# A change to a kernel

A Trainium2 kernel in Tile for eight cores. Each change is traced through the code before it is run; then its result is given, and at the end why.

## The inputs

From the reference program:

~~~python
D_MODEL = 1024
BATCH = 1
SEQ = 1024
DEPTH = 1
EPS = 1e-5
D_SSD = D_MODEL
SSD_HEAD_DIM = 64
SSD_HEADS = D_SSD // SSD_HEAD_DIM
SSD_GROUPS = 2
SSD_HEADS_PER_GROUP = SSD_HEADS // SSD_GROUPS
SSD_STATE = 128
CONV_WIDTH = 4
CHUNK = 128
D_XBC = D_SSD + 2 * SSD_GROUPS * SSD_STATE
D_ATTN = D_MODEL
ATTN_HEADS = 8
ATTN_QK_DIM = 64
ATTN_V_DIM = D_ATTN // ATTN_HEADS
D_QK = ATTN_HEADS * 2 * ATTN_QK_DIM
Q_BLOCK = 128
D_MIX = D_SSD + D_ATTN
SPLITS = [D_SSD,
          D_SSD + D_XBC,
          D_SSD + D_XBC + SSD_HEADS,
          D_SSD + D_XBC + SSD_HEADS + D_QK,
          D_SSD + D_XBC + SSD_HEADS + 2 * D_QK,
          D_SSD + D_XBC + SSD_HEADS + 2 * D_QK + D_ATTN]
D_IN_PROJ = SPLITS[-1] + D_ATTN
kernel_name = 'hybrid_ssd_diffattn_block'
_drawn_inputs = setup_float32
def setup_float32(seed: int = 0) -> dict:
    key = jax.random.key(0)
    ks = jax.random.split(key, 18)
    f32 = jnp.float32
    x = jax.random.normal(ks[0], (BATCH, SEQ, D_MODEL), f32)
    norm_gain = 1.0 + 0.02 * jax.random.normal(ks[1], (DEPTH, D_MODEL), f32)
    w_in = jax.random.normal(ks[2], (DEPTH, D_MODEL, D_IN_PROJ), f32) * D_MODEL ** -0.5
    conv_w = jax.random.normal(ks[3], (DEPTH, CONV_WIDTH, D_XBC), f32) * CONV_WIDTH ** -0.5
    conv_b = 0.02 * jax.random.normal(ks[4], (DEPTH, D_XBC), f32)
    u = jax.random.uniform(ks[5], (DEPTH, SSD_HEADS), f32)
    dt0 = jnp.exp(u * (math.log(0.1) - math.log(0.001)) + math.log(0.001))
    dt_bias = dt0 + jnp.log(-jnp.expm1(-dt0))
    a_log = jnp.log(jax.random.uniform(ks[6], (DEPTH, SSD_HEADS), f32, 1.0, 16.0))
    d_skip = 1.0 + 0.1 * jax.random.normal(ks[7], (DEPTH, SSD_HEADS), f32)
    ssd_norm_gain = 1.0 + 0.02 * jax.random.normal(ks[8], (DEPTH, D_SSD), f32)
    lambda_q1 = 0.1 * jax.random.normal(ks[9], (DEPTH, ATTN_QK_DIM), f32)
    lambda_k1 = 0.1 * jax.random.normal(ks[10], (DEPTH, ATTN_QK_DIM), f32)
    lambda_q2 = 0.1 * jax.random.normal(ks[11], (DEPTH, ATTN_QK_DIM), f32)
    lambda_k2 = 0.1 * jax.random.normal(ks[12], (DEPTH, ATTN_QK_DIM), f32)
    subln_gain = 1.0 + 0.02 * jax.random.normal(ks[13], (DEPTH, ATTN_V_DIM), f32)
    w_out = jax.random.normal(ks[14], (DEPTH, D_MIX, D_MODEL), f32) * D_MIX ** -0.5
    final_norm_gain = 1.0 + 0.02 * jax.random.normal(ks[15], (D_MODEL,), f32)
    return {'x': x, 'norm_gain': norm_gain, 'w_in': w_in, 'conv_w': conv_w,
            'conv_b': conv_b, 'dt_bias': dt_bias, 'a_log': a_log, 'd_skip': d_skip,
            'ssd_norm_gain': ssd_norm_gain, 'lambda_q1': lambda_q1,
            'lambda_k1': lambda_k1, 'lambda_q2': lambda_q2, 'lambda_k2': lambda_k2,
            'subln_gain': subln_gain, 'w_out': w_out, 'final_norm_gain': final_norm_gain}
def setup_float32(seed=0):
    import zlib
    import numpy as np
    out = dict(_drawn_inputs(seed))
    spreads = {}
    factors = {'conv_b': 3.783,
     'ssd_norm_gain': 21.381,
     'lambda_q1': 35.295,
     'lambda_k1': 51.372,
     'lambda_k2': 29.048,
     'subln_gain': 39.536,
     'final_norm_gain': 8.181,
     'lambda_q2': 8.0}
    for name, (base, spread) in spreads.items():
        noise = np.random.default_rng([zlib.crc32(name.encode()), seed]).standard_normal(out[name].shape)
        drawn = base * np.exp(spread * noise) if base else spread * noise
        out[name] = __import__('jax').numpy.asarray(drawn.astype(out[name].dtype))
    for name, factor in factors.items():
        out[name] = (out[name] * factor).astype(out[name].dtype)
    return out
def setup_inputs():
    return {k: jnp.asarray(v).astype(jnp.bfloat16) for k, v in setup_float32(0).items()}
~~~

## The kernel

This version passes the check below.

~~~python
import ml_dtypes
import numpy as np
import concourse.bass as bass
from concourse import mybir
F32 = mybir.dt.float32
BF16 = mybir.dt.bfloat16
ALU = mybir.AluOpType
ACTF = mybir.ActivationFunctionType
PE = mybir.EngineType.PE
DVE = mybir.EngineType.DVE
ACT = mybir.EngineType.Activation
POOL = mybir.EngineType.Pool
NOSYNC = mybir.DependencyInfo(mybir.DependencyClass.NoSync, mybir.DependencyReason.DATA)
SYNC = mybir.DependencyInfo(mybir.DependencyClass.Sync, mybir.DependencyReason.DATA)
SHARD8 = ("core_a", "core_b", "hbm")
EPS = 1e-5
LAMBDA_INIT = 0.2
P = 128
HALF = 512
NEG = -1.0e30
OSC = 2.0 ** -8
OMAX = 1.6e18
OOVF = 3.4028235e38 * OSC * OSC
def input_shard_spec():
    return {
        "dt_bias": (None, SHARD8),
        "a_log": (None, SHARD8),
        "d_skip": (None, SHARD8),
    }
ORDER = """
d d d d d d a0 a0 a0 a0 a2 a2 a0 d d d d a2 a2 a3 a3 d d d a3 a3 a1 a1 a0 a0 a2 d d a0 a0 a1 a1 d d
t a0 d d a3 d d a2 a2 s0 s0 s0 s0 a7 a7 a2 a2 a1 s0 s0 s0 s0 a5 a5 a0 d d a4 a4 d d a3 a3 a4 a4 a1
a1 a4 a4 a5 a5 a2 s0 s0 s0 s0 s0 a0 a0 d d a5 a5 a4 a1 a1 a6 a6 a1 a6 a6 d d a5 d d a3 a3 s0 s0 a1
a6 a6 a6 d d d d a4 a4 a4 a4 a3 s0 s0 a5 a5 a5 a5 s1 s1 s1 s1 a3 a4 a4 a1 a1 a2 a7 a7 p0 a4 d d s1
s1 s1 s1 a2 a2 s1 s1 s1 s1 s1 a4 a3 a3 a5 a5 o0 o0 o0 a7 a7 a5 a4 a4 s1 s1 a7 a6 a6 a6 a6 o0 o0 a5
f0 f0 s1 s1 a5 a5 f0 f0 p1 a7 a7 a7 a7 a7 a7 o1 o1 o1 a7 o1 o1 a6 a6 a6 a7 a6 f1 f1 o2 o2 o2 a6 a6
a7 a7 f1 f1 o2 o2 f2 f2 f2 f2
"""
def _tables():
    i = np.arange(P)
    ident = np.eye(P, dtype=np.float32)
    triu = (i[:, None] <= i[None, :]).astype(np.float32)
    pat64 = (i[:, None] % 64 == i[None, :] % 64).astype(np.float32) / 1024.0
    pat32 = (i[:, None] % 32 == i[None, :] % 32).astype(np.float32) / 1024.0
    small = np.concatenate([ident, triu], axis=1).astype(ml_dtypes.bfloat16)
    pats = np.concatenate([pat64, pat32], axis=1)
    bias = (8.0 * 2.0 ** -(np.arange(8) + 1.0)).astype(np.float32)[:, None]
    mask = np.ones((8, 6), np.float32)
    mask[0, 0:3] = 0.0
    return small, pats, bias, mask
def kernel(tc, ins, outs):
    nc = tc.nc
    out = outs[0]
    x, w_in, w_out = ins["x"], ins["w_in"], ins["w_out"]
    small_np, pats_np, bias_np, mask_np = _tables()
    small_t = nc.inline_tensor(small_np, name="tbl_small")
    pats_t = nc.inline_tensor(pats_np, name="tbl_pats")
    bias_t = nc.inline_tensor(bias_np, name="tbl_bias")
    mask_t = nc.inline_tensor(mask_np, name="tbl_mask")
    pid = nc.partition_id()
    from contextlib import ExitStack
    with ExitStack() as es:
        const = es.enter_context(tc.sbuf_pool(name="const", bufs=1))
        work = es.enter_context(tc.sbuf_pool(name="work", bufs=2))
        psA = es.enter_context(tc.psum_pool(name="psA", bufs=2))
        psD = es.enter_context(tc.psum_pool(name="psD", bufs=2))
        psS = es.enter_context(tc.psum_pool(name="psS", bufs=2))
        psW = es.enter_context(tc.psum_pool(name="psW", bufs=2))
        es.enter_context(tc.manual_schedule(engines={PE, DVE, ACT, POOL, mybir.EngineType.SP}))
        def act(out_, in_, func, **kw):
            return nc.scalar.activation(out_, in_, func, **kw)
        def gated(inst, after):
            tc.add_manual_dep(inst.ins, after.ins.name, SYNC, reason="bandwidth order")
            return inst
        def chain(prev, cur):
            return cur
        def bc(ap, shape):
            return ap.to_broadcast(shape)
        def silu_tanh(out_, z, t):
            nc.vector.scalar_tensor_tensor(out_, t, 1.0, z, ALU.add, ALU.mult)
        wsec = {}
        def wtile(name, n):
            t = const.tile([P, 8, n], BF16, name=f"w_{name}")
            wsec[name] = t
            return t
        def wload(eng, dst, off, k0=0, k1=8):
            return eng.dma_start(out=dst, in_=w_in[0, k0 * P:k1 * P, off].rearrange("(k p) n -> p k n", p=P))
        w_bc = wtile("bc", 512)
        w4 = const.tile([P, 4, 8, 128], BF16, name="w4")
        w_q, w_k, w_xs, w_zs = (w4[:, i, :, :] for i in range(4))
        wn = wtile("n", 258)
        kT = [const.tile([P, HALF], BF16, name=f"kT{i}") for i in range(2)]
        vN = [const.tile([P, 4, P], BF16, name=f"vN{i}") for i in range(2)]
        snd_bc = const.tile([P, 8, 2, 2, 64], BF16, name="snd_bc")
        rcv_bc = const.tile([P, 2, 2, 8, 64], BF16, name="rcv_bc")
        rcv_s = [const.tile([P, 8, 64], BF16, name=f"rcv_s{i}") for i in range(2)]
        snd_s = [const.tile([P, 8, 64], BF16, name=f"snd_s{i}") for i in range(2)]
        PIECES = [(0, 64), (512, 32), (768, 32)]
        snd_a = [const.tile([P, 8, n], BF16, name=f"snd_a{i}") for i, (_, n) in enumerate(PIECES)]
        rcv_a = [const.tile([P, 8, n], BF16, name=f"rcv_a{i}") for i, (_, n) in enumerate(PIECES)]
        snd_o = [const.tile([P, n * 8], BF16, name=f"snd_o{i}") for i, (_, n) in enumerate(PIECES)]
        rcv_o = [w_bc] + [w4[:, 2 * i:2 * i + 2, :, :].rearrange("p a k n -> p (a k n)").rearrange("p (r f) -> p r f", r=8) for i in range(2)]
        st = const.tile([P, 2, P], F32, name="st")
        stb = const.tile([P, 9, P], BF16, name="stb")
        xT = [const.tile([P, 8, 8, 64], BF16, name=f"xT{i}") for i in range(2)]
        xsR = [const.tile([P, 3 + HALF], BF16, name=f"xsR{i}") for i in range(2)]
        D = [dict() for _ in range(2)]
        shared = [t[:] for t in xT + [rcv_bc] + rcv_s + rcv_a + rcv_o[:1]] + rcv_o[1:]
        cc = es.enter_context(tc.collective(replica_groups=[list(range(8))], shared_outs=shared, sems=11))
        sem_i = [0]
        def exchange(dst, src, **kw):
            s = cc.sems[sem_i[0]]
            sem_i[0] += 1
            inc = cc.remote_dma_broadcast_einops(dst, src, remote_sem=s, **kw)
            return lambda: cc.wait_inc(s, inc, acquire=[dst])
        xo = const.tile([P, 1024], BF16, name="xo")
        xh = const.tile([P, 1024], BF16, name="xh")
        ngrow = const.tile([8, P], BF16, name="ngrow")
        grow = const.tile([9, P], BF16, name="grow")
        cwr = const.tile([4, 640], BF16, name="cwr")
        hmask = const.tile([P, 1], F32, name="hmask")
        small = const.tile([P, 256], BF16, name="small")
        patsT = const.tile([P, 256], F32, name="patsT")
        cb_row = const.tile([P, 5, 128], BF16, name="cb_row")
        conv_w, conv_b = ins["conv_w"], ins["conv_b"]
        ident, triu = small[:, 0:128], small[:, 128:256]
        ones = const.tile([P, 1], BF16, name="ones")
        mhalf = const.tile([P, 8], F32, name="mhalf")
        nc.vector.memset(mhalf[:], -0.5)
        warm = const.tile([P, 1], F32, name="warm")
        act(warm[:], mhalf[:, 0:1], ACTF.Tanh)
        nc.vector.memset(cb_row[:], 0.0)
        nc.vector.memset(ones[:], 1.0)
        nc.sync.dma_start(out=xo[0:64, :], in_=x[0, bass.ds(pid * 64, 64), :])
        nc.scalar.dma_start(out=xo[64:128, :], in_=x[0, bass.ds(pid * 64 + HALF, 64), :])
        nc.sync.dma_start(out=small[:], in_=small_t[:, :])
        nc.scalar.dma_start(out=ngrow[:], in_=ins["norm_gain"][0, :].rearrange("(k p) -> k p", p=P))
        nc.scalar.dma_start(out=cwr[:, 128:640], in_=conv_w[0, :, 1024:1536])
        nc.scalar.dma_start(out=cb_row[0:1, 1:5, :].rearrange("o b p -> o (b p)"), in_=conv_b[0:1, 1024:1536])
        nc.gpsimd.dma_start(out=xh[0:3, :], in_=x[0, bass.ds((pid * 64 + 1021) % 1024, 3), :])
        nc.gpsimd.dma_start(out=xh[3:6, :], in_=x[0, bass.ds(pid * 64 + 509, 3), :])
        nc.gpsimd.dma_start(out=hmask[0:6, :], in_=mask_t[bass.ds(pid, 1), :].rearrange("a p -> p a"))
        slope = const.tile([P, 1], F32, name="slope")
        nc.gpsimd.dma_start(out=slope[:], in_=bias_t[bass.ds(pid, 1), 0].partition_broadcast(P))
        nc.gpsimd.dma_start(out=cwr[:, 0:128], in_=conv_w[0, :, bass.ds(pid * 128, 128)])
        nc.gpsimd.dma_start(out=cb_row[0:1, 0, :], in_=conv_b[0:1, bass.ds(pid * 128, 128)])
        nc.gpsimd.dma_start(out=grow[0:8, :], in_=ins["ssd_norm_gain"][0, :].rearrange("(k p) -> k p", p=P))
        nc.gpsimd.dma_start(out=grow[8:9, :], in_=ins["subln_gain"][0:1, :])
        for k0 in (0, 4):
            wload(nc.sync, w_bc[:, k0:k0 + 4, :], slice(2048, 2560), k0, k0 + 4)
        wload(nc.sync, w_q, bass.ds(pid * 128 + 2576, 128))
        dtb = const.tile([P, 2], BF16, name="dtb")
        alog = const.tile([P, 2], BF16, name="alog")
        dsk = const.tile([P, 1], BF16, name="dsk")
        lamv = const.tile([P, 4, 64], BF16, name="lamv")
        nc.sync.dma_start(out=dtb[:], in_=ins["dt_bias"][0, :].partition_broadcast(P))
        nc.sync.dma_start(out=alog[:], in_=ins["a_log"][0, :].partition_broadcast(P))
        for h in range(2):
            nc.sync.dma_start(out=dsk[h * 64:(h + 1) * 64, :], in_=ins["d_skip"][0, h:h + 1].partition_broadcast(64))
        for i, nm in enumerate(("lambda_q1", "lambda_k1", "lambda_q2", "lambda_k2")):
            nc.sync.dma_start(out=lamv[:, i, :], in_=ins[nm][0, :].partition_broadcast(P))
        nc.gpsimd.memset(st[:, 0, :], 0.0)
        nc.gpsimd.memset(stb[:, 0, :], 0.0)
        nc.gpsimd.memset(xsR[0][:, 0:3], 0.0)
        pats = {64: patsT[:, 0:128], 32: patsT[:, 128:256]}
        cols = const.tile([P, 52], F32, name="cols")
        diag = const.tile([P, 5, 4, P], BF16, name="diag")
        def build_diag(blocks):
            for b in blocks:
                for t in range(4):
                    c = 32 + 4 * b + t
                    nc.vector.tensor_scalar(diag[:, b, t, :], ident, cols[:, c:c + 1], 0.5, ALU.mult, ALU.mult)
        dtbf = const.tile([P, 2], F32, name="dtbf")
        dskf = const.tile([P, 1], F32, name="dskf")
        aneg = const.tile([P, 2], F32, name="aneg")
        lprod = const.tile([P, 2, 64], F32, name="lprod")
        lsum = const.tile([P, 2], F32, name="lsum")
        lneg = const.tile([P, 1], F32, name="lneg")
        lexp = const.tile([P, 2], F32, name="lexp")
        sgh = const.tile([P, 8], F32, name="sgh")
        ag4 = const.tile([P, 1], F32, name="ag4")
        def small_consts():
            nc.vector.tensor_copy(dtbf[:], dtb[:])
            nc.vector.tensor_copy(dskf[:], dsk[:])
            act(aneg[:], alog[:], ACTF.Exp)
            nc.vector.tensor_scalar(aneg[:], aneg[:], -1.0, None, ALU.mult)
            for i in range(2):
                nc.vector.tensor_tensor_reduce(lprod[:, i, :], lamv[:, 2 * i, :], lamv[:, 2 * i + 1, :], 1.0, 0.0, ALU.mult, ALU.add, lsum[:, i:i + 1])
            act(lexp[:], lsum[:], ACTF.Exp)
            nc.vector.scalar_tensor_tensor(lneg[:], lexp[:, 1:2], -LAMBDA_INIT, lexp[:, 0:1], ALU.add, ALU.subtract)
            nc.vector.tensor_scalar(lneg[:], lneg[:], OSC, None, ALU.mult)
            nc.vector.tensor_scalar(sgh[:], cols[:, 8:16], 0.5, None, ALU.mult)
            nc.vector.tensor_scalar(ag4[:], cols[:, 16:17], 0.5 * (1.0 - LAMBDA_INIT), None, ALU.mult)
        wo = const.tile([P, 16, 1024], BF16, name="wo")
        ss = work.tile([P, 2], F32, name="ss")
        junk = wo[:, 0, :]
        act(junk[:, 0:512], xo[:, 0:512], ACTF.Square, accum_out=ss[:, 0:1])
        nc.vector.tensor_tensor_reduce(junk[:, 512:1024], xo[:, 512:1024], xo[:, 512:1024], 1.0, 1024 * EPS, ALU.mult, ALU.add, ss[:, 1:2])
        ms = work.tile([P, 1], F32, name="ms")
        nc.vector.tensor_scalar(ms[:], ss[:, 0:1], ss[:, 1:2], 1.0 / 1024, ALU.add, ALU.mult)
        rs = work.tile([P, 1], F32, name="rs")
        nc.gpsimd.tensor_tensor(rs[:], ms[:], mhalf[:, 0:1], ALU.pow)
        hss_ = work.tile([P, 1], F32, name="hss_")
        junk2 = wo[:, 1, :]
        act(junk2[0:6, :], xh[0:6, :], ACTF.Square, accum_out=hss_[0:6, :])
        nc.vector.tensor_scalar(xo[:], xo[:], rs[:], None, ALU.mult)
        hms = work.tile([P, 1], F32, name="ms")
        nc.vector.tensor_scalar(hms[0:6, :], hss_[0:6, :], 1.0 / 1024, EPS, ALU.mult, ALU.add)
        hrs = work.tile([P, 1], F32, name="rs")
        nc.gpsimd.tensor_tensor(hrs[0:6, :], hms[0:6, :], mhalf[0:6, 0:1], ALU.pow)
        prow = psD.tile([P, 8], BF16, name="pd")
        nc.tensor.transpose(prow[:], ngrow[:], ident[0:8, 0:8])
        nc.vector.tensor_copy(cols[:, 0:8], prow[:])
        xoT = const.tile([P, 8, 2, 67], BF16, name="xoT")
        pt = psA.tile([P, 8, 2, 64], BF16, name="ps")
        for k in range(8):
            nc.tensor.transpose(pt[:, k, :, :].rearrange("p h t -> p (h t)"), xo[:, k * P:(k + 1) * P], ident)
        ng_b = cols[:, 0:8].unsqueeze(2)
        gate0 = nc.vector.tensor_tensor(xoT[:, :, 0, 3:67], pt[:, :, 0, :], bc(ng_b, [P, 8, 64]), ALU.mult)
        wait_x0 = exchange(xT[0][:], xoT[:, :, 0, 3:67], repeat="R p k t -> S p k R t")
        nc.vector.tensor_scalar(xh[0:6, :], xh[0:6, :], hrs[0:6, :], hmask[0:6, :], ALU.mult, ALU.mult)
        nc.vector.tensor_tensor(xoT[:, :, 1, 3:67], pt[:, :, 1, :], bc(ng_b, [P, 8, 64]), ALU.mult)
        ph = psA.tile([P, 8, 2, 3], BF16, name="ps")
        for k in range(8):
            nc.tensor.transpose(ph[:, k, :, :].rearrange("p h t -> p (h t)"), xh[0:6, k * P:(k + 1) * P], ident[0:6, 0:6])
        for h in range(2):
            nc.vector.tensor_tensor(xoT[:, :, h, 0:3], ph[:, :, h, :], bc(ng_b, [P, 8, 3]), ALU.mult)
        biasT = const.tile([P, 1024], F32, name="biasT")
        nc.gpsimd.iota(biasT[:], [[1, 1024]], base=-896, channel_multiplier=-1, allow_small_or_imprecise_dtypes=True)
        nc.gpsimd.tensor_scalar(biasT[:], biasT[:], slope[:], 1.0, ALU.mult, ALU.mult)
        nc.gpsimd.affine_select(biasT[:], biasT[:], [[-1, 1024]], ALU.is_ge, NEG, base=896, channel_multiplier=1)
        gated(wload(nc.sync, w_k, bass.ds(pid * 128 + 3600, 128)), gate0)
        wload(nc.sync, wn[:, :, 0:128], bass.ds(pid * 128 + 4624, 128))
        wload(nc.sync, wn[:, :, 128:256], bass.ds(pid * 128 + 5648, 128))
        wload(nc.sync, wn[:, :, 256:258], bass.ds(pid * 2 + 2560, 2))
        wload(nc.sync, w_xs, bass.ds(pid * 128 + 1024, 128))
        wload(nc.sync, w_zs, bass.ds(pid * 128, 128))
        prow2 = psD.tile([P, 44], BF16, name="pd")
        for b in range(5):
            nc.tensor.transpose(prow2[:, 24 + 4 * b - 0:28 + 4 * b], cwr[:, b * P:(b + 1) * P], ident[0:4, 0:4])
        nc.tensor.transpose(prow2[:, 0:9], grow[:], ident[0:9, 0:9])
        nc.vector.tensor_copy(cols[:, 32:52], prow2[:, 24:44])
        nc.vector.tensor_copy(cols[:, 8:17], prow2[:, 0:9])
        build_diag((1, 2, 3, 4))
        nc.vector.tensor_scalar(cb_row[:], cb_row[:], 0.5, None, ALU.mult)
        raw = work.tile([P, 4, 2, 67], BF16, name="bcraw", bufs=1)
        for bp in range(2):
            pr = psA.tile([P, 2, 2, 67], F32, name="ps")
            prev = None
            for b in range(2):
                bb = 2 * bp + b
                for k in range(8):
                    prev = chain(prev, nc.tensor.matmul(pr[:, b, :, :], w_bc[:, k, bb * P:(bb + 1) * P], xoT[:, k, :, :], start=(k == 0), stop=(k == 7)))
            if bp == 0:
                act(raw[:, 0:2, :, :], pr[:], ACTF.Copy)
            else:
                nc.vector.tensor_copy(raw[:, 2:4, :, :], pr[:])
        pc = psA.tile([P, 4, 2, 64], F32, name="ps")
        prev = None
        for b in range(4):
            for t in range(4):
                prev = chain(prev, nc.tensor.matmul(pc[:, b, :, :], diag[:, 1 + b, t, :], raw[:, b, :, t:t + 64], start=(t == 0), stop=False))
            prev = chain(prev, nc.tensor.matmul(pc[:, b, :, :], cb_row[:, 1 + b, :], bc(ones[:], [P, 128]), start=False, stop=True))
        e = work.tile([P, 512], F32, name="xse")
        pcf = pc[:].rearrange("p b h t -> p (b h t)")
        act(e[:], pcf, ACTF.Tanh)
        sv = work.tile([P, 512], BF16, name="bcs", bufs=1)
        silu_tanh(sv[:], pcf, e[:])
        svv = sv[:].rearrange("p (b g n) -> p b g n", b=2, g=2)
        for g in range(2):
            nc.vector.tensor_copy(snd_bc[:, g * 4:(g + 1) * 4].rearrange("p s b h t -> p s b (h t)"), svv[:, :, g, :].unsqueeze(1).to_broadcast([P, 4, 2, 128]))
        wait_bc = exchange(rcv_bc[:], snd_bc[:], rearrange="R p S b h t -> S p b h R t")
        wait_x1 = exchange(xT[1][:], xoT[:, :, 1, 3:67], repeat="R p k t -> S p k R t")
        wait_x0()
        build_diag((0,))
        small_consts()
        xres = [const.tile([P, n * 8], BF16, name=f"xres{i}") for i, (_, n) in enumerate(PIECES)]
        gfs = {n: const.tile([P, n * 8], BF16, name=f"gf{n}") for n in (64, 32)}
        def late_loads():
            for q4 in range(4):
                gated(nc.sync.dma_start(out=wo[:, q4 * 4:(q4 + 1) * 4, :], in_=w_out[0, q4 * 512:(q4 + 1) * 512, :].rearrange("(r p) d -> p r d", p=P)), D[0]["v_done"])
            for (t0, n), t in zip(PIECES, xres):
                f = n * 8
                for j in range(P // n):
                    nc.sync.dma_start(out=t[j * n:(j + 1) * n, :], in_=x[0, bass.ds(pid * n + t0, n), j * f:(j + 1) * f])
            for n, t in gfs.items():
                f = n * 8
                for j in range(P // n):
                    nc.sync.dma_start(out=t[j * n:(j + 1) * n, :], in_=ins["final_norm_gain"][j * f:(j + 1) * f].partition_broadcast(n))
            nc.sync.dma_start(out=patsT[:], in_=pats_t[:, :])
        def proj_T(hf, w):
            pq = psA.tile([P, HALF], F32, name="ps")
            for k in range(8):
                nc.tensor.matmul(pq[:], w[:, k, :], xT[hf][:, k, :, :], start=(k == 0), stop=(k == 7))
            return pq
        def stage_proj(hf):
            d = D[hf]
            pq = proj_T(hf, w_q)
            yield
            d["qT"] = work.tile([P, HALF], BF16, name="qT")
            act(d["qT"][:], pq[:], ACTF.Copy)
            yield
            pk = proj_T(hf, w_k)
            yield
            act(kT[hf][:], pk[:], ACTF.Copy)
            yield
            d["sza"] = work.tile([P, 4, P], BF16, name="sza")
            n = 258 if hf == 0 else 256
            for b in range(4):
                pn = psA.tile([P, n], F32, name="ps")
                for k in range(8):
                    nc.tensor.matmul(pn[:], xT[hf][:, k, 2 * b:2 * b + 2, :].rearrange("p r t -> p (r t)"), wn[:, k, 0:n], start=(k == 0), stop=(k == 7))
                yield
                d["v_done"] = act(vN[hf][:, b, :], pn[:, 0:128], ACTF.Copy)
                e = work.tile([P, P], F32, name="zae")
                act(e[:], pn[:, 128:256], ACTF.Tanh, scale=0.5)
                silu_tanh(d["sza"][:, b, :], pn[:, 128:256], e[:])
                if hf == 0:
                    nc.vector.tensor_tensor(dtr[:, b, :], pn[:, 256:258], dtbf[:], ALU.add)
                yield
        dtr = const.tile([P, 8, 2], F32, name="dtr")
        def stage_dt():
            pn = psD.tile([P, 4, 2], F32, name="pd")
            prev = None
            for b in range(4):
                for k in range(8):
                    prev = chain(prev, nc.tensor.matmul(pn[:, b, :], xT[1][:, k, 2 * b:2 * b + 2, :].rearrange("p r t -> p (r t)"), wn[:, k, 256:258], start=(k == 0), stop=(k == 7)))
            nc.vector.tensor_tensor(dtr[:, 4:8, :], pn[:], dtbf[:].unsqueeze(1).to_broadcast([P, 4, 2]), ALU.add)
            ab = work.tile([P, 16], F32, name="ab", bufs=1)
            dtrf = dtr[:].rearrange("p c h -> p (c h)")
            nc.vector.scalar_tensor_tensor(ab[:], dtrf, -1.0, dtrf, ALU.mult, ALU.max)
            act(ab[:], ab[:], ACTF.Exp, scale=-1.0)
            act(ab[:], ab[:], ACTF.Ln, bias=1.0)
            dt = work.tile([P, 16], F32, name="dt", bufs=1)
            nc.vector.scalar_tensor_tensor(dt[:], dtrf, 0.0, ab[:], ALU.max, ALU.add)
            adt = work.tile([P, 8, 2], F32, name="adt", bufs=1)
            nc.vector.tensor_tensor(adt[:], dt[:].rearrange("p (c h) -> p c h", h=2), aneg[:].unsqueeze(1).to_broadcast([P, 8, 2]), ALU.mult)
            hi = work.tile([P, 16], BF16, name="adth", bufs=1)
            adtf = adt[:].rearrange("p c h -> p (c h)")
            nc.vector.tensor_copy(hi[:], adtf)
            lo = work.tile([P, 16], BF16, name="adtl", bufs=1)
            nc.vector.tensor_tensor(lo[:], adtf, hi[:], ALU.subtract)
            for hf in range(2):
                for nm, t in (("dt", dt), ("hi", hi), ("lo", lo)):
                    D[hf][nm] = t[:, hf * 8:(hf + 1) * 8]
        def stage_xz(hf):
            d = D[hf]
            px = proj_T(hf, w_xs)
            yield
            act(xsR[hf][:, 3:3 + HALF], px[:], ACTF.Copy)
            if hf == 0:
                nc.vector.tensor_copy(xsR[1][:, 0:3], xsR[0][:, HALF:HALF + 3])
            yield
            pz = proj_T(hf, w_zs)
            yield
            e2 = work.tile([P, HALF], F32, name="xse")
            act(e2[:], pz[:], ACTF.Tanh, scale=0.5)
            d["szs"] = work.tile([P, HALF], BF16, name="szs")
            silu_tanh(d["szs"][:], pz[:], e2[:])
            yield
            pc = psA.tile([P, HALF], F32, name="ps")
            for t in range(4):
                nc.tensor.matmul(pc[:], diag[:, 0, t, :], xsR[hf][:, t:t + HALF], start=(t == 0), stop=False)
            nc.tensor.matmul(pc[:], cb_row[:, 0, :], bc(ones[:], [P, HALF]), start=False, stop=True)
            yield
            e = work.tile([P, HALF], F32, name="xse")
            act(e[:], pc[:], ACTF.Tanh)
            d["xs"] = work.tile([P, HALF], BF16, name="xsS")
            silu_tanh(d["xs"][:], pc[:], e[:])
            yield
        def tok_view(t, hf):
            if hf == 0:
                return t[:].rearrange("p s t -> p (s t)")
            return t[:].rearrange("p s (q t) -> p q s t", q=2)
        def stage_ssd(hf):
            d = D[hf]
            BT = rcv_bc[:, 0, hf, :, :].rearrange("p r t -> p (r t)")
            CT = rcv_bc[:, 1, hf, :, :].rearrange("p r t -> p (r t)")
            pa = psD.tile([P, 8], F32, name="pd")
            nc.tensor.matmul(pa[:], triu, d["hi"], start=True, stop=False)
            nc.tensor.matmul(pa[:], triu, d["lo"], start=False, stop=True)
            acs = work.tile([P, 8], F32, name="acs")
            nc.vector.tensor_copy(acs[:], pa[:])
            L = work.tile([P, 2, 4, P], BF16, name="L", bufs=1)
            ecs = work.tile([P, 2, 4, P], BF16, name="ecs", bufs=1)
            fin = work.tile([P, 2, 4, 2], F32, name="fin")
            for h in range(2):
                pb = psD.tile([P, 4, P], F32, name="pd")
                seg = work.tile([P, 4, P], F32, name="seg", bufs=1)
                prev = None
                for c in range(4):
                    prev = chain(prev, nc.tensor.matmul(pb[:, c, :], bc(d["hi"][:, 2 * c + h:2 * c + h + 1], [P, P]), triu, start=True, stop=False))
                    prev = chain(prev, nc.tensor.matmul(pb[:, c, :], bc(d["lo"][:, 2 * c + h:2 * c + h + 1], [P, P]), triu, start=False, stop=True))
                yield
                nc.vector.tensor_copy(fin[:, 0, :, h], pb[:, :, P - 1])
                for c in range(4):
                    act(seg[:, c, :], pb[:, c, :], ACTF.Relu, scale=-1.0, bias=acs[:, 2 * c + h:2 * c + h + 1])
                yield
                act(L[:, h, :, :], seg[:], ACTF.Exp, scale=-1.0)
                act(ecs[:, h, :, :], pb[:], ACTF.Exp)
                yield
                nc.gpsimd.tensor_tensor(CTd_of(d)[:, h, :], CT, ecs[:, h, :, :].rearrange("p c l -> p (c l)"), ALU.mult)
                yield
            nc.vector.tensor_tensor(fin[:, 1, :, :], fin[:, 0, :, :], acs[:].rearrange("p (c h) -> p c h", h=2), ALU.subtract)
            fe = work.tile([P, 2, 4, 2], F32, name="fe")
            act(fe[:], fin[:], ACTF.Exp)
            pcb = psD.tile([P, 4, P], F32, name="pd")
            prev = None
            for c in range(4):
                sl = slice(c * P, (c + 1) * P)
                prev = chain(prev, nc.tensor.matmul(pcb[:, c, :], BT[:, sl], CT[:, sl], start=True, stop=True))
            yield
            cbm = work.tile([P, 4, P], BF16, name="cbm", bufs=1)
            nc.vector.tensor_tensor(cbm[:], pcb[:], triu.unsqueeze(1).to_broadcast([P, 4, P]), ALU.mult)
            M = work.tile([P, 2, 4, P], BF16, name="M", bufs=1)
            for h in range(2):
                nc.vector.tensor_tensor(M[:, h, :, :], L[:, h, :, :], cbm[:], ALU.mult)
            yield
            pxb = psD.tile([P, 8, P], BF16, name="pd")
            pxn = pxb[:, 0:4, :].rearrange("p c (h d) -> p (c h) d", h=2)
            pbn = pxb[:, 4:8, :]
            for c in range(4):
                sl = slice(c * P, (c + 1) * P)
                nc.tensor.transpose(pxn[:, 2 * c:2 * c + 2, :].rearrange("p h d -> p (h d)"), d["xs"][:, sl], ident)
            for c in range(4):
                sl = slice(c * P, (c + 1) * P)
                nc.tensor.transpose(pbn[:, c, :], BT[:, sl], ident)
            yield
            bn = work.tile([P, 4, P], BF16, name="bn", bufs=1)
            act(bn[:], pbn, ACTF.Copy)
            xdt = work.tile([P, 8, 64], BF16, name="xdt")
            nc.vector.tensor_tensor(xdt[:], pxn, d["dt"].unsqueeze(2).to_broadcast([P, 8, 64]), ALU.mult)
            yield
            xdd = work.tile([P, 8, 64], BF16, name="xdd", bufs=1)
            nc.gpsimd.tensor_tensor(xdd[:], xdt[:], fe[:, 1, :, :].rearrange("p c h -> p (c h)").unsqueeze(2).to_broadcast([P, 8, 64]), ALU.mult)
            yield
            pst = psD.tile([P, 4, P], F32, name="pd")
            prev = None
            for c in range(4):
                prev = chain(prev, nc.tensor.matmul(pst[:, c, :], bn[:, c, :], xdd[:, 2 * c:2 * c + 2, :].rearrange("p h d -> p (h d)"), start=True, stop=True))
            yield
            for c in range(4):
                g = hf * 4 + c
                for h in range(2):
                    hs = slice(h * 64, (h + 1) * 64)
                    nc.vector.scalar_tensor_tensor(st[:, (g + 1) % 2, hs], st[:, g % 2, hs], fe[:, 0, c, h:h + 1], pst[:, c, hs], ALU.mult, ALU.add)
                nc.gpsimd.tensor_copy(stb[:, g + 1, :], st[:, (g + 1) % 2, :])
            yield
            py = psD.tile([P, 4, P], F32, name="pd")
            prev = None
            for c in range(4):
                g = hf * 4 + c
                for h in range(2):
                    hs = slice(h * 64, (h + 1) * 64)
                    prev = chain(prev, nc.tensor.matmul(py[hs, c, :], xdt[:, 2 * c + h, :], M[:, h, c, :], start=True, stop=False))
                    prev = chain(prev, nc.tensor.matmul(py[hs, c, :], stb[:, g, hs], d["CTd"][:, h, c * P:(c + 1) * P], start=False, stop=True))
            yield
            t1 = work.tile([P, HALF], BF16, name="yt1", bufs=1)
            nc.vector.scalar_tensor_tensor(t1[:], d["xs"][:], dskf[:], py[:].rearrange("p c l -> p (c l)"), ALU.mult, ALU.add)
            if hf == 0:
                nc.vector.tensor_tensor(tok_view(snd_s[hf], hf), t1[:], d["szs"][:], ALU.mult)
            else:
                q = lambda a: a.rearrange("p (q s t) -> p q s t", q=2, s=8)
                nc.vector.tensor_tensor(tok_view(snd_s[hf], hf), q(t1[:]), q(d["szs"][:]), ALU.mult)
            d["wait_s"] = exchange(rcv_s[hf][:], snd_s[hf][:], rearrange="R p S t -> S p R t")
            yield
        def CTd_of(d):
            if "CTd" not in d:
                d["CTd"] = work.tile([P, 2, HALF], BF16, name="CTd", bufs=1)
            return d["CTd"]
        att_wait = {}
        def attn(i):
            hf, b = divmod(i, 4)
            d = D[hf]
            nk = (i + 1) * P
            sn = work.tile([P, 2, 1024], F32, name="sn", bufs=3)
            nmx = work.tile([P, 2, 2], F32, name="nmx", bufs=4)
            nch = (nk + 511) // 512
            for ch in range(nch):
                k0, k1 = ch * 512, min(nk, ch * 512 + 512)
                pss = []
                for m in range(2):
                    ms_ = slice(m * 64, (m + 1) * 64)
                    ps = psS.tile([P, 512], F32, name="S")
                    nc.tensor.matmul(ps[:, 0:k1 - k0], d["qT"][ms_, b * P:(b + 1) * P], kT[ch][ms_, 0:k1 - k0], start=True, stop=True)
                    pss.append(ps)
                yield
                for m in range(2):
                    init = 3.0e38 if ch == 0 else nmx[:, m, ch - 1:ch]
                    t0 = 896 - i * P + k0
                    nc.vector.tensor_tensor_reduce(sn[:, m, k0:k1], pss[m][:, 0:k1 - k0], biasT[:, t0:t0 + k1 - k0], -0.125, init, ALU.add, ALU.min, nmx[:, m, ch:ch + 1])
                yield
            E = work.tile([P, 2, 1024], BF16, name="E", bufs=3)
            rsum = work.tile([P, 2], F32, name="rsum", bufs=3)
            for m in range(2):
                act(E[:, m, 0:nk], sn[:, m, 0:nk], ACTF.Exp, scale=-1.0, bias=nmx[:, m, nch - 1:nch], accum_out=rsum[:, m:m + 1])
                yield
            rr = work.tile([P, 2], F32, name="rr", bufs=3)
            nc.vector.reciprocal(rr[:], rsum[:])
            dg = work.tile([P, 2, P], BF16, name="dg", bufs=3)
            nc.gpsimd.tensor_scalar(dg[:, 0, :], ident, rr[:, 0:1], OSC, ALU.mult, ALU.mult)
            nc.gpsimd.tensor_scalar(dg[:, 1, :], ident, rr[:, 1:2], lneg[:], ALU.mult, ALU.mult)
            yield
            wT = work.tile([P, 8, P], BF16, name="wT")
            for g0 in range(0, i + 1, 4):
                g1 = min(i + 1, g0 + 4)
                pw = psW.tile([P, 4, P], F32, name="pw")
                for j in range(g0, g1):
                    for m in range(2):
                        nc.tensor.matmul(pw[:, j - g0, :], E[:, m, j * P:(j + 1) * P], dg[:, m, :], start=(m == 0), stop=(m == 1))
                yield
                act(wT[:, g0:g1, :], pw[:, 0:g1 - g0, :], ACTF.Copy)
                yield
            po = psW.tile([P, P], F32, name="pw")
            for j in range(i + 1):
                nc.tensor.matmul(po[:], wT[:, j, :], vN[j // 4][:, j % 4, :], start=(j == 0), stop=(j == i))
            osq = work.tile([P, P], BF16, name="osq")
            oss = work.tile([P, 1], F32, name="oss", bufs=3)
            oc = work.tile([P, P], BF16, name="oc", bufs=3)
            yield
            nc.vector.tensor_scalar(oc[:], po[:], OMAX, -OMAX, ALU.min, ALU.max)
            act(osq[:], oc[:], ACTF.Square, accum_out=oss[:])
            yield
            om = work.tile([P, 1], F32, name="om")
            nc.vector.tensor_scalar(om[:], oss[:], 1.0 / 128, EPS * OSC * OSC, ALU.mult, ALU.add)
            orr = work.tile([P, 1], F32, name="orr")
            nc.gpsimd.tensor_tensor(orr[:], om[:], mhalf[:, 0:1], ALU.pow)
            yield
            om2 = work.tile([P, 1], F32, name="om2")
            nc.vector.scalar_tensor_tensor(om2[:], oss[:], OOVF, orr[:], ALU.is_le, ALU.mult)
            ya = work.tile([P, P], BF16, name="ya")
            nc.vector.scalar_tensor_tensor(ya[:], oc[:], om2[:], d["sza"][:, b, :], ALU.mult, ALU.mult)
            yield
            pt_ = psW.tile([P, P], BF16, name="pw")
            nc.tensor.transpose(pt_[:], ya[:], ident)
            yield
            pc_ = 0 if i < 4 else 1 + (i - 4) // 2
            n = PIECES[pc_][1]
            r = P // n
            o = (i % 4 if i < 4 else i % 2) * r
            nc.vector.tensor_scalar(snd_a[pc_][:, o:o + r, :].rearrange("p s t -> p (s t)"), pt_[:], ag4[:], None, ALU.mult)
            if o + r == 8:
                att_wait[pc_] = exchange(rcv_a[pc_][:], snd_a[pc_][:], rearrange="R p S t -> S p R t")
            yield
        def out_mm(ps_, act_ap, r0, cnt, wbase, n):
            f = n * 8
            for r in range(cnt):
                for j in range(P // n):
                    nc.tensor.matmul(ps_[j * n:(j + 1) * n, 0:f], act_ap[:, r0 + r, :], wo[:, wbase + r, j * f:(j + 1) * f], start=(r == 0), stop=(r == cnt - 1))
        accs = {}
        def prep_s(hf):
            d = D[hf]
            d["wait_s"]()
            t2 = work.tile([P, 8, 64], BF16, name="t2")
            nc.vector.tensor_tensor(t2[:], rcv_s[hf][:], rcv_s[hf][:], ALU.mult)
            rg = work.tile([P, 8, 64], BF16, name="rg")
            nc.gpsimd.tensor_tensor(rg[:], rcv_s[hf][:], bc(sgh[:].unsqueeze(2), [P, 8, 64]), ALU.mult)
            d["t2"], d["rg"] = t2, rg
        def stage_out_s(pi):
            t0, n = PIECES[pi]
            f = n * 8
            hf = 0 if pi == 0 else 1
            d = D[hf]
            ts = slice(0, 64) if pi == 0 else slice((pi - 1) * 32, pi * 32)
            pss = psA.tile([P, 2], F32, name="ps")
            prev = None
            for g in range(2):
                for r in range(4):
                    for j in range(P // n):
                        prev = chain(prev, nc.tensor.matmul(pss[j * n:(j + 1) * n, g:g + 1], d["t2"][:, g * 4 + r, ts], ones[:, 0:1], start=(r == 0), stop=(r == 3), skip_group_check=True))
            yield
            ms_ = work.tile([P, 2], F32, name="sms")
            nc.vector.tensor_scalar(ms_[:], pss[:], 0.25 / 512, EPS, ALU.mult, ALU.add)
            rs_ = work.tile([P, 2], F32, name="srs")
            nc.gpsimd.tensor_tensor(rs_[:], ms_[:], mhalf[:, 0:2], ALU.pow)
            prev_acc = xres[pi]
            for g in range(2):
                po = psA.tile([P, HALF], F32, name="ps")
                out_mm(po, d["rg"][:, :, ts], g * 4, 4, g * 4, n)
                yield
                acc = work.tile([P, HALF], F32, name=f"acc{g}", bufs=1 if g == 0 else 2)
                nc.vector.scalar_tensor_tensor(acc[:, 0:f], po[:, 0:f], rs_[:, g:g + 1], prev_acc[:, 0:f], ALU.mult, ALU.add)
                prev_acc = accs[pi] = acc
                yield
        def stage_out_a(pi):
            t0, n = PIECES[pi]
            f = n * 8
            att_wait[pi]()
            po = psA.tile([P, HALF], F32, name="ps")
            out_mm(po, rcv_a[pi], 0, 8, 8, n)
            yield
            h = work.tile([P, HALF], F32, name="xse")
            nc.vector.tensor_tensor(h[:, 0:f], po[:, 0:f], accs[pi][:, 0:f], ALU.add)
            hs_ = work.tile([P, HALF], BF16, name="hsq", bufs=1)
            hss = work.tile([P, 1], F32, name="hss")
            act(hs_[:, 0:f], h[:, 0:f], ACTF.Square, accum_out=hss[:])
            yield
            pm = psA.tile([P, 1], F32, name="ps")
            nc.tensor.matmul(pm[:], pats[n], hss[:], start=True, stop=True)
            yield
            hm = work.tile([P, 1], F32, name="hm")
            nc.vector.tensor_scalar(hm[:], pm[:], EPS, None, ALU.add)
            hr = work.tile([P, 1], F32, name="hr")
            nc.gpsimd.tensor_tensor(hr[:], hm[:], mhalf[:, 0:1], ALU.pow)
            nc.vector.scalar_tensor_tensor(snd_o[pi][:], h[:, 0:f], hr[:], gfs[n][:], ALU.mult, ALU.mult)
            exchange(rcv_o[pi] if pi else rcv_o[pi][:], snd_o[pi][:], repeat="R p f -> S p R f")()
            for j in range(P // n):
                eng = nc.sync if pi < 2 or j % 2 == 0 else nc.scalar
                eng.dma_start(out=out[0, t0:t0 + 8 * n, j * f:(j + 1) * f].rearrange("(r t) d -> t r d", t=n), in_=rcv_o[pi][j * n:(j + 1) * n, :, :])
            yield
        def stage_late():
            late_loads()
            wait_x1()
            wait_bc()
            yield
        def stage_dts():
            stage_dt()
            yield
        def stage_prep(hf):
            prep_s(hf)
            yield
        def dense():
            for hf in range(2):
                yield from stage_proj(hf)
                if hf == 0:
                    yield from stage_late()
                yield from stage_xz(hf)
        gens = {f"a{i}": attn(i) for i in range(8)}
        gens.update({f"s{i}": stage_ssd(i) for i in range(2)})
        gens.update({f"p{i}": stage_prep(i) for i in range(2)})
        gens.update({f"o{i}": stage_out_s(i) for i in range(3)})
        gens.update({f"f{i}": stage_out_a(i) for i in range(3)})
        gens.update({"d": dense(), "t": stage_dts()})
        for tok in ORDER.split():
            next(gens[tok])
        for tok, g in gens.items():
            assert next(g, None) is None and not list(g), tok
~~~

## The check

Each version is built for the chip and then run in the instruction-level simulator with its race detector on. The run must end, and the outputs must be finite and agree with the reference within bounds. A version can fail by a data race, a semaphore race, a deadlock, NaN or inf, wrong values, a read of memory that it has not written, or a refusal by the build. The simulator fills memory that was never written with NaN and refuses most reads of bytes that still belong to an earlier tile. Tile gives a tile its slot at its first write; tiles of one tag take their slots in the order in which the code first writes them, while other ready work may be reordered; a deadlock over slots is found when the kernel is built.

## Change 1, to the kernel above

~~~diff
--- before.py
+++ after.py
@@ -272,6 +272,8 @@
         wait_bc = exchange(rcv_bc[:], snd_bc[:], rearrange="R p S b h t -> S p b h R t")
         wait_x1 = exchange(xT[1][:], xoT[:, :, 1, 3:67], repeat="R p k t -> S p k R t")
         wait_x0()
+        wait_bc()
+        wait_x1()
         build_diag((0,))
         small_consts()
         xres = [const.tile([P, n * 8], BF16, name=f"xres{i}") for i, (_, n) in enumerate(PIECES)]
@@ -610,8 +612,6 @@
             yield
         def stage_late():
             late_loads()
-            wait_x1()
-            wait_bc()
             yield
         def stage_dts():
             stage_dt()
~~~

### Trace

1. Hunk one adds `wait_bc()` and `wait_x1()` after `wait_x0()`, ahead of `build_diag((0,))` and `small_consts()`. These are the waits on `cc.sems[1]` and `cc.sems[2]`, acquiring `rcv_bc` and `xT[1]`. Hunk two removes the same two calls, in the opposite order, from `stage_late`, leaving `late_loads()` and `yield`. No tile, pool tag, bank or shape changes.

2. Semaphore numbers come from `sem_i[0]` when `exchange` is called, not when its lambda is called. The calls run x0 (0), bc (1), x1 (2), then s0, s1, a0 to a2 and o0 to o2, which makes 11, matching `sems=11`. Calling the lambda earlier does not renumber anything, and `inc` is stored in the closure. Each semaphore still has one exchange and one wait, so the bc and x1 increments cannot meet each other's wait. No count is disturbed by swapping the two waits.

3. Are the names bound? `wait_bc` and `wait_x1` are assigned on the two lines directly above `wait_x0()`, so yes. `stage_late` keeps its `yield`, so it remains a generator and takes the same single `d` token. The ORDER string and the final `assert next(g, None) is None` see the same number of yields.

4. Can the earlier waits close a cycle between cores? Every core runs the same program. The bc send needs `snd_bc`, which comes from `sv`, `pc`, `raw`, `w_bc` and `xoT`. All of these are written from local DMA loads and local compute above the send. The x1 send needs `xoT[:, :, 1, 3:67]`, written from `pt` and `cols` well above. Neither send reads `xT[0]`, `rcv_bc`, `xT[1]`, `cols` 32:36 through `diag[:, 0]`, or any result of `small_consts`. Both sends precede the first of the three waits on every core.

5. Which engine carries `wait_inc` is not printed. Taking each in turn: on Pool, the affine_select and both `pow` operations precede it. On DVE, the `snd_bc` copies precede it. On ACT, the Tanh into `e` precedes it. On PE, the `pc` matmuls precede it. On SP, the `w_bc`, `w_q`, `w_k`, `wn`, `w_xs` and `w_zs` loads precede it. In every case the producers of both sends are ahead of the waits in program order, so none is stranded behind one.

6. Does the gate on SP matter? `late_loads` gates the `wo` DMAs on `D[0]["v_done"]`, the ACT copy of `vN[0][:, 3, :]`. That copy needs `xT[0]`, `wn` and `pn`. If SP held the waits, previously x1 was awaited behind the gated loads; now it is awaited before them. `v_done` does not need any load issued in `late_loads`: `patsT`, `xres`, `gfs` and `wo` are first consumed in the output stages. Neither order is cyclic.

7. Are later readers still behind the acquire? `xT[1]` is read first in `stage_dt` (token `t`) and in `stage_proj(1)`. `rcv_bc` is read first in `stage_ssd(0)` as `CT` and `BT`. All are traced after the acquire, now further after it. No instruction between the new and old place touches either buffer: `stage_proj(0)` uses `xT[0]`, and `small_consts` uses `lamv`, `cols`, `dtb` and `alog`.

8. Does any removed ordering guard reuse of a shared buffer? `rcv_o[0]` is `w_bc`, overwritten by peers in `stage_out_a(0)`. A peer reaches that send only after its own bc wait and after `att_wait[0]`, whose data each core sends after its `w_bc` matmuls. `w4` as `rcv_o[1:]` likewise follows the attention exchanges 1 and 2, and the s1 exchange through `accs`, fed by `w_q`, `w_k`, `w_xs` and `w_zs`. The waits are earlier, not missing, so these chains survive. `xT[1]` and `rcv_bc` have no local writer or reader before the remote data, and no second use as a destination.

9. Neighbours: `build_diag((0,))` writes `diag[:, 0]` on DVE from `cols[:, 32:36]`, already copied from `prow2`. `small_consts` reads `cols[:, 8:17]`, also copied. Their values do not depend on the waits. Arithmetic is untouched, so values and finiteness stay as they were; less overlap may cost time.

10. No fault stands. The riskiest new access is the early `wait_x1()`, blocking before half 0's projection. It closes on the `exchange(xT[1][:], ...)` line, issued above all waits from purely local data. The unseen engine of `wait_inc` leaves a small remainder. The forecast is a pass.

Verdict before the run: it passes the check (chance of passing: 91 in 100).

### Result

The version passed the check.

## Why change 1 passed

A near version failed with a data race:

~~~text
concourse.bass_interp.WorkerRaceCondition: Worker process crashed during simulation: 1 (exit code 1), 2 (exit code 1), 3 (exit code 1), 4 (exit code 1), 5 (exit code 1), 6 (exit code 1), 7 (exit code 1), 8 (exit code 1)
Worker 1 raised bass_rust.RaceCondition: Multi-core race on xT1_146: prior op issued by core 0, current op issued by core 0 (detected on core 0)
READ(xT1_146) without proper synchronization with prior op WRITE(xT1_146) that updates collective_2_88 to 2, but this READ only waited on collective_2_88 >= 0.
[cut]
~~~

From that version to this one:

~~~diff
--- before.py
+++ after.py
@@ -29,11 +29,11 @@
     }
 ORDER = """
-d d d d d a0 d a0 d a2 a2 d a0 a0 d a3 a3 d d a1 d t d d a0 d d a0 a2 d a1 d a2 d a3 s0 d s0 a3 d a1
-d a0 a3 a2 a1 a7 a0 s0 d a7 d s0 a4 a0 a3 s0 a4 d a3 a4 a2 s0 a2 a4 s0 a1 a3 a3 a5 d a5 a5 a0 s0 a4
-a5 a2 a4 a2 s1 a1 a6 a1 s0 a3 a0 a0 a4 a0 s0 d d d a5 a1 a4 a6 a2 s0 a4 s0 s0 d d a5 s1 a6 a1 d a6
-s1 s0 a5 a7 s0 a2 d a7 a1 d a6 s0 a5 s1 a4 d s1 a6 d a6 a4 a5 a5 s1 s0 a1 a4 d a5 a1 s1 a1 a4 p0 s1
-a4 s1 s1 a6 a2 s1 a2 o0 a3 o0 a3 s1 a6 a5 a3 a4 s1 a5 o0 a7 a5 o0 a4 s1 o0 a7 s1 a4 a6 f0 a6 a5 a7
-s1 a5 f0 a7 f0 a7 a6 s1 a5 f0 a7 a6 a7 p1 a6 o1 a7 o1 a6 o1 o1 o1 a6 a7 o2 a6 f1 a7 f1 a7 a7 o2 o2
-f1 a7 f1 o2 f2 o2 f2 f2 f2
+d d d d d d a0 a0 a0 a0 a2 a2 a0 d d d d a2 a2 a3 a3 d d d a3 a3 a1 a1 a0 a0 a2 d d a0 a0 a1 a1 d d
+t a0 d d a3 d d a2 a2 s0 s0 s0 s0 a7 a7 a2 a2 a1 s0 s0 s0 s0 a5 a5 a0 d d a4 a4 d d a3 a3 a4 a4 a1
+a1 a4 a4 a5 a5 a2 s0 s0 s0 s0 s0 a0 a0 d d a5 a5 a4 a1 a1 a6 a6 a1 a6 a6 d d a5 d d a3 a3 s0 s0 a1
+a6 a6 a6 d d d d a4 a4 a4 a4 a3 s0 s0 a5 a5 a5 a5 s1 s1 s1 s1 a3 a4 a4 a1 a1 a2 a7 a7 p0 a4 d d s1
+s1 s1 s1 a2 a2 s1 s1 s1 s1 s1 a4 a3 a3 a5 a5 o0 o0 o0 a7 a7 a5 a4 a4 s1 s1 a7 a6 a6 a6 a6 o0 o0 a5
+f0 f0 s1 s1 a5 a5 f0 f0 p1 a7 a7 a7 a7 a7 a7 o1 o1 o1 a7 o1 o1 a6 a6 a6 a7 a6 f1 f1 o2 o2 o2 a6 a6
+a7 a7 f1 f1 o2 o2 f2 f2 f2 f2
 """
 def _tables():
@@ -273,4 +273,6 @@
         wait_x1 = exchange(xT[1][:], xoT[:, :, 1, 3:67], repeat="R p k t -> S p k R t")
         wait_x0()
+        wait_bc()
+        wait_x1()
         build_diag((0,))
         small_consts()
@@ -611,6 +613,4 @@
         def stage_late():
             late_loads()
-            wait_x1()
-            wait_bc()
             yield
         def stage_dts():
~~~

Facts about the tools settle that `wait_inc` as called here executes nothing: it declares a count, and this core's later accesses to the `acquire=[dst]` buffer wait for it. The declaration must therefore be traced before the first reader of `xT[1]`, which is token `t`, `stage_dt`.

Change 1 puts `wait_x1()` and `wait_bc()` before every generator, so no ORDER can put a reader first. Both exchanges are already issued above from local data.

The near version had the two waits in `stage_late`, which runs in the thirteenth `d` token, because `stage_proj(0)` uses twelve (four, then two for each of four blocks). Its ORDER has exactly twelve `d` before `t`, so `stage_dt` reads `xT[1]` undeclared. The message matches: a READ of `xT1_146` "only waited on collective_2_88 >= 0", where x1 is `cc.sems[2]`.

The ORDER in this version has seventeen `d` before `t`. The passing kernel uses the same ORDER, so its late waits were protected by that count alone. Now the wait's own position protects the read too.

On a chip. No chip run of this version is shown, and a pass in the simulator leaves that open.

The trace in hindsight. The forecast was right. Step 7 decided it: it names `stage_dt` (token `t`) and says its read is "traced after the acquire", though it counts no ORDER tokens.

Step 2 is false in "then s0, s1, a0 to a2 and o0 to o2". The calls run s0, attention 0, s1, attention 1, o0, attention 2, o1, o2; the total stays 11.

Step 10 is false in "blocking before half 0's projection": `wait_inc` holds no engine, and of the received buffers that projection reads only `xT[0]`. For the same reason step 9 is wrong in "less overlap may cost time": the declaration executes nothing, and no instruction between its new and old place touches either buffer, so here the move takes away no overlap.

Steps 5 and 6 rested on an unseen engine for the wait; the settled facts remove that doubt, and the pass agrees.

To carry over. When an acquire-only collective wait moves among interleaved generators, count the schedule tokens to confirm that it is traced before the first token that reads the received buffer.
